# Conv phase: rescheduling of the normalisation scale, high-part and low-part steps for the next block across ScalarE and VectorE

A Trainium2 kernel in raw Bass, reviewed for correctness before it was run.

## The reference

~~~python
import jax, jax.numpy as jnp
from jax import lax
import numpy as np
D_MODEL = 1024
BATCH = 1
SEQ = 4096
DEPTH = 1
CHUNK = 64
D_MIX = D_MODEL
D_RWKV = D_MIX // 2
HEAD_DIM = 64
N_HEADS_RWKV = D_RWKV // HEAD_DIM
D_CONV = D_MIX - D_RWKV
CONV_WIDTH = 31
DECAY_LORA = 64
AAA_LORA = 64
MV_LORA = 32
N_SHIFT = 4 * D_RWKV + DECAY_LORA + AAA_LORA
N_IN = N_SHIFT + 3 * D_CONV
RMS_EPS = 1e-6
GN_EPS = 64e-5
LN_EPS = 1e-5
kernel_name = 'hybrid_rwkv7_conformer_conv_trunk'
def rmsnorm(x, g):
    xf = x.astype(jnp.float32)
    y = xf * lax.rsqrt(jnp.mean(xf * xf, axis=-1, keepdims=True) + RMS_EPS)
    return (y * g.astype(jnp.float32)).astype(x.dtype)
def layer_norm(x, g, b):
    xf = x.astype(jnp.float32)
    mu = jnp.mean(xf, axis=-1, keepdims=True)
    var = jnp.mean(jnp.square(xf - mu), axis=-1, keepdims=True)
    y = (xf - mu) * lax.rsqrt(var + LN_EPS) * g.astype(jnp.float32) + b.astype(jnp.float32)
    return y.astype(x.dtype)
def group_norm_heads(o, g, b):
    mu = jnp.mean(o, axis=-1, keepdims=True)
    var = jnp.mean(jnp.square(o - mu), axis=-1, keepdims=True)
    return (o - mu) * lax.rsqrt(var + GN_EPS) * g.astype(jnp.float32) + b.astype(jnp.float32)
def token_shift(p, mu):
    prev = jnp.pad(p, ((0, 0), (1, 0), (0, 0)))[:, :-1]
    return p + (prev - p) * mu
def split_heads(t):
    B, S, _ = t.shape
    return t.reshape(B, S, N_HEADS_RWKV, HEAD_DIM)
def wkv7_scan(r, w, k, v, kk, a):
    B, S, H, N = r.shape
    def step(state, inp):
        r_t, w_t, k_t, v_t, kk_t, a_t = inp
        sa = jnp.einsum('bhvk,bhk->bhv', state, -kk_t)
        state = (state * w_t[:, :, None, :]
                 + sa[..., None] * (kk_t * a_t)[:, :, None, :]
                 + v_t[..., None] * k_t[:, :, None, :])
        y = jnp.einsum('bhvk,bhk->bhv', state, r_t)
        return state, y
    xs = tuple(jnp.moveaxis(t.astype(jnp.float32), 1, 0) for t in (r, w, k, v, kk, a))
    s0 = jnp.zeros((B, H, N, N), jnp.float32)
    _, ys = lax.scan(step, s0, xs)
    return jnp.moveaxis(ys, 0, 1)
def causal_depthwise_conv(x, w, b):
    K, C = w.shape
    out = lax.conv_general_dilated(
        x, w[:, None, :].astype(x.dtype), window_strides=(1,), padding=[(K - 1, 0)],
        dimension_numbers=('NWC', 'WIO', 'NWC'), feature_group_count=C)
    return out + b
def setup_inputs(seed: int = 0) -> dict:
    key = jax.random.key(seed)
    ks = jax.random.split(key, 24)
    f32 = jnp.float32
    nrm = lambda k, shape, s: jax.random.normal(k, shape, f32) * s
    L, Lv = DEPTH, DEPTH - 1
    return {
        'x': nrm(ks[0], (BATCH, SEQ, D_MODEL), 1.0),
        'pre_g': 1.0 + nrm(ks[1], (L, D_MODEL), 0.05),
        'post_g': 1.0 + nrm(ks[2], (L, D_MODEL), 0.05),
        'w_in': nrm(ks[3], (L, D_MODEL, N_IN), D_MODEL ** -0.5),
        'mu_shift': jax.random.uniform(ks[4], (L, N_SHIFT), f32),
        'w0': jax.random.uniform(ks[5], (L, D_RWKV), f32, -5.0, 0.0),
        'w_up': nrm(ks[6], (L, DECAY_LORA, D_RWKV), 0.5 * DECAY_LORA ** -0.5),
        'a0': nrm(ks[7], (L, D_RWKV), 0.1),
        'a_up': nrm(ks[8], (L, AAA_LORA, D_RWKV), AAA_LORA ** -0.5),
        'v0': nrm(ks[9], (Lv, D_RWKV), 0.1),
        'v_down': nrm(ks[10], (Lv, D_RWKV, MV_LORA), D_RWKV ** -0.5),
        'v_up': nrm(ks[11], (Lv, MV_LORA, D_RWKV), MV_LORA ** -0.5),
        'k_k': 0.85 + nrm(ks[12], (L, D_RWKV), 0.05),
        'k_a': 1.0 + nrm(ks[13], (L, D_RWKV), 0.05),
        'r_k': nrm(ks[14], (L, N_HEADS_RWKV, HEAD_DIM), 0.1),
        'gn_g': 1.0 + nrm(ks[15], (L, D_RWKV), 0.05),
        'gn_b': nrm(ks[16], (L, D_RWKV), 0.01),
        'dw_w': nrm(ks[17], (L, CONV_WIDTH, D_CONV), CONV_WIDTH ** -0.5),
        'dw_b': nrm(ks[18], (L, D_CONV), 0.01),
        'ln_g': 1.0 + nrm(ks[19], (L, D_CONV), 0.05),
        'ln_b': nrm(ks[20], (L, D_CONV), 0.01),
        'w_out': nrm(ks[21], (L, D_MIX, D_MODEL), D_MIX ** -0.5),
    }
def reference(x, pre_g, post_g, w_in, mu_shift, w0, w_up, a0, a_up, v0, v_down, v_up,
              k_k, k_a, r_k, gn_g, gn_b, dw_w, dw_b, ln_g, ln_b, w_out):
    B, S, _ = x.shape
    H, N = N_HEADS_RWKV, HEAD_DIM
    v_first = None
    for l in range(DEPTH):
        h = rmsnorm(x, pre_g[l])
        p = h @ w_in[l]
        ps = token_shift(p[..., :N_SHIFT], mu_shift[l])
        r, k, v, z_r = (ps[..., i * D_RWKV:(i + 1) * D_RWKV] for i in range(4))
        wd = ps[..., 4 * D_RWKV:4 * D_RWKV + DECAY_LORA]
        ad = ps[..., 4 * D_RWKV + DECAY_LORA:]
        w_log = -jax.nn.softplus(-(w0[l] + jnp.tanh(wd) @ w_up[l])) - 0.5
        decay = jnp.exp(-jnp.exp(w_log.astype(jnp.float32)))
        a = jax.nn.sigmoid(a0[l] + ad @ a_up[l])
        if l == 0:
            v_first = v
        else:
            nu = jax.nn.sigmoid(v0[l - 1] + (v @ v_down[l - 1]) @ v_up[l - 1])
            v = v + (v_first - v) * nu
        kk = split_heads(k * k_k[l]).astype(jnp.float32)
        kk = kk * lax.rsqrt(jnp.maximum(jnp.sum(kk * kk, axis=-1, keepdims=True), 1e-24))
        k = k * (1.0 + (a - 1.0) * k_a[l])
        rh, kh, vh = split_heads(r), split_heads(k), split_heads(v)
        o = wkv7_scan(rh, split_heads(decay), kh, vh, kk, split_heads(a))
        o = group_norm_heads(o, gn_g[l].reshape(H, N), gn_b[l].reshape(H, N))
        o = o + jnp.sum(rh * kh * r_k[l], axis=-1, keepdims=True).astype(jnp.float32) * vh.astype(jnp.float32)
        y_rwkv = o.reshape(B, S, D_RWKV).astype(x.dtype) * jax.nn.silu(z_r)
        pc = p[..., N_SHIFT:]
        u, gt, z_c = (pc[..., i * D_CONV:(i + 1) * D_CONV] for i in range(3))
        c = causal_depthwise_conv(u * jax.nn.sigmoid(gt), dw_w[l], dw_b[l])
        c = layer_norm(c, ln_g[l], ln_b[l])
        y_conv = jax.nn.silu(c) * jax.nn.silu(z_c)
        out = jnp.concatenate([y_rwkv, y_conv], axis=-1) @ w_out[l]
        x = x + rmsnorm(out, post_g[l])
    return x
_drawn_inputs = setup_inputs
def setup_inputs(seed=0):
    import zlib
    import numpy as np
    out = dict(_drawn_inputs(seed))
    spreads = {}
    factors = {'w_up': 3.283, 'gn_b': 8.0, 'dw_b': 7.358, 'ln_b': 8.0}
    for name, (base, spread) in spreads.items():
        noise = np.random.default_rng([zlib.crc32(name.encode()), seed]).standard_normal(out[name].shape)
        drawn = base * np.exp(spread * noise) if base else spread * noise
        out[name] = __import__('jax').numpy.asarray(drawn.astype(out[name].dtype))
    for name, factor in factors.items():
        out[name] = (out[name] * factor).astype(out[name].dtype)
    return out
~~~

## The kernel before

This version passed the check below.

Parts that the change does not touch are left out, as marked.

~~~python
import math
from contextlib import ExitStack
import numpy as np
import concourse.bass as bass
from concourse import mybir
from concourse.alu_op_type import AluOpType as ALU
F32 = mybir.dt.float32
F32R = mybir.dt.float32r
F16 = mybir.dt.float16
I32 = mybir.dt.int32
ACT = mybir.ActivationFunctionType
AX = mybir.AxisListType.X
RMAX = bass.bass_isa.ReduceOp.max
P = 128
SEQ, D = 4096, 1024
DR = 512
DC = 512
NP = DR // P
HD = 64
NH = DR // HD
CH = 64
TAPS = 31
HALO = TAPS - 1
LORA = 64
NSH = 4 * DR + 2 * LORA
NU = NSH // P
NIN = NSH + 3 * DC
KB = D // P
TB = 512
NB = SEQ // TB
TT = 128
JT = TB // TT
RB = 256
NRB = SEQ // RB
RJ = RB // TT
NT = SEQ // TT
KAPPA = float(np.exp(-0.5))
H_SCALE = 1024.0
W_TOP = 16384.0
RMS_EPS, GN_EPS, LN_EPS = 1e-6, 64e-5, 1e-5
CREDIT = 1
LEVELS = (2, 4, 8, 16, 32)
# ... lines 43 to 87 left out
W_STAGES = 5
def weights_phase(nc, w_in, pre_g, whi_r, wlo_r, whi_c, wlo_c, unscale):
    with ExitStack() as ctx:
        sb = lambda name, shape, dt=F32: ctx.enter_context(nc.sbuf_tensor(name, shape, dt))
        sem = lambda name: ctx.enter_context(nc.semaphore(name))
# ... lines 93 to 113 left out
        def _(sp):
            with nc.allow_non_contiguous_dma("64 columns of one number"):
                sp.dma_start(gcol[:], pre_g.rearrange("a (k p) -> p (a k)", p=P)).then_inc(g_loaded, 16)
            for n, (kb, stage) in enumerate(loads):
                if n >= W_STAGES:
                    sp.wait_ge(w_freed, n - W_STAGES + 1 if n < KB else n + 1)
                sp.dma_start(wbuf[:, stage, :], w_in[0, kb * P:(kb + 1) * P, :]).then_inc(w_loaded[stage], 16)
        @block.gpsimd
# ... lines 122 to 150 left out
        def _(act):
            act.wait_ge(gs_ready, 1)
            for n, (kb, stage) in enumerate(splits):
                if n >= W_STAGES:
                    act.wait_ge(w_loaded[stage], 16 * loads_of(stage, KB + n - W_STAGES + 1))
                for hi, cs in ((whi_r, slice(0, NSH)), (whi_c, slice(NSH, NIN))):
                    act.activation(hi[:, kb, :], wbuf[:, stage, cs], ACT.Copy,
                                   scale=gs[:, kb:kb + 1]).then_inc(hi_done, 1)
CONV_CONSTS = ["ident", "mean"]
UNIT_ORDER = [("gate", 0), ("value", 0)]
# ... lines 161 to 163 left out
def conv_phase(nc, shapes, x, dw_w, dw_b, ln_g, ln_b, whi, wlo, unscale, ht_dram, y_dram):
    cst, load_shapes = shapes
    with ExitStack() as ctx:
        sb = lambda name, shape, dt=F32: ctx.enter_context(nc.sbuf_tensor(name, shape, dt))
        ps = lambda name, shape, dt=F32: ctx.enter_context(nc.psum_tensor(name, shape, dt))
        sem = lambda name: ctx.enter_context(nc.semaphore(name))
        xt = sb("c_x", [P, JT, D])
        hh = sb("c_h_hi", [P, D], F16)
        hl = sb("c_h_lo", [P, D], F16)
        ht = sb("c_hT", [P, 2, KB, TB], F16)
        ident16 = sb("c_ident16", [P, P], F16)
        ss = sb("c_ss", [P, JT])
        rs = sb("c_rs", [P, JT])
        rt = sb("c_rt", [P, JT])
        G = sb("c_glu", [P, NP, HALO + TB])
        acc = sb("c_acc", [P, 2, NP, TB])
# ... lines 180 to 182 left out
        tn = sb("c_tanh_n", [P, 2, TB])
        wcv = sb("c_w", [P, NP, TAPS])
        cols = sb("c_cols", [P, 3, NP])
        half = sb("c_half", [P, 3])
# ... lines 187 to 192 left out
        ss_ready = sem("c_ss_ready")
        rs_ready = sem("c_rs_ready")
        hi_ready = sem("c_hi_ready")
        lo_ready = sem("c_lo_ready")
        tp_filled, tp_drained = sem("c_tp_filled"), sem("c_tp_drained")
        ht_stored = sem("c_hT_stored")
        pj_filled = sem("c_pj_filled")
# ... lines 200 to 217 left out
        block = ctx.enter_context(nc.Block())
        x_v = x[0].rearrange("(n j p) d -> n p j d", p=P, j=JT)
        def unit_filled(i, kind, b):
            return CREDIT + i * 3 * NP + UNIT_ORDER.index((kind, b)) + 1
# ... lines 222 to 230 left out
        def _(sp):
            for credited in (ss_ready, rs_ready, hi_ready, lo_ready, tp_filled, tp_drained, ht_stored, pj_filled,
                             gate_ready, glu_ready, tz_ready, sz_ready, acc_ready, halo_kept, mean_filled, cen_ready,
                             sq_ready, sq_used, std_ready, n_ready, aff_ready, tn_ready, y_ready, y_stored):
                sp.sem_inc(credited, CREDIT)
            load_shapes(sp, c_loaded)
            with nc.allow_non_contiguous_dma("small constants"):
                for b in range(NP):
                    sp.dma_start(wcv[:, b, :], dw_w[0, :, b * P:(b + 1) * P].rearrange("t p -> p t")).then_inc(c_loaded, 16)
                for k, c in enumerate((dw_b, ln_g, ln_b)):
                    sp.dma_start(cols[:, k, :], c.rearrange("a (b p) -> p (a b)", p=P)).then_inc(c_loaded, 16)
            def first():
                sp.dma_start(xt[:], x_v[0]).then_inc(x_loaded, 16)
            def store_y(i, buf):
                sp.wait_ge(y_ready, CREDIT + i * NP)
                sp.dma_start(y_dram[:, bass.ds((i - 1) * TB, TB)].rearrange("(b p) t -> p b t", p=P),
                             acc[:, 1 - buf]).then_inc(y_stored, 16)
            def step(i, buf, has_last, has_next):
                sp.wait_ge(tp_drained, CREDIT + i * 8 + 8)
                for b in range(TB // RB):
                    sp.dma_start(ht_dram[i * (TB // RB) + b], ht[:, :, :, b * RB:(b + 1) * RB]).then_inc(ht_stored, 16)
                if has_next:
                    sp.wait_ge(lo_ready, CREDIT + i * JT + JT)
                    sp.wait_ge(hi_ready, CREDIT + i * JT + JT)
                    sp.dma_start(xt[:], x_v[i + 1]).then_inc(x_loaded, 16)
                if has_last:
                    store_y(i, buf)
            run(sp, step, first, store_y)
            sp.wait_ge(y_stored, CREDIT + NB * 16)
            sp.wait_ge(ht_stored, CREDIT + NB * 32)
        @block.scalar
        def _(act):
            ch = Chain(act, ech)
            act.wait_ge(setup, 2)
            def squares(i):
                act.wait_ge(x_loaded, i * 16 + 16)
                act.wait_ge(tp_filled, CREDIT + i * 8)
                for j in range(JT):
                    last = act.activation(hh[:], xt[:, j, :], ACT.Square, accum_out=ss[:, j:j + 1])
                    if j < JT - 1:
                        ch.link(last)
                last.then_inc(ss_ready, 1)
                ch.restart()
                act.wait_ge(ss_ready, CREDIT + i + 1)
            def parts(i):
                act.wait_ge(rs_ready, CREDIT + i + 1)
                def high(j):
                    act.wait_ge(tp_filled, CREDIT + (i * 8 + 2 * j - 1 if j else i * 8))
                    if j:
                        act.wait_ge(lo_ready, CREDIT + i * JT + j)
                    act.activation(hh[:], xt[:, j, :], ACT.Copy, scale=rs[:, j:j + 1]).then_inc(hi_ready, 1)
                high(0)
                act.wait_ge(ht_stored, CREDIT + i * 32)
                act.wait_ge(pj_filled, CREDIT + i * 12)
                for j in range(JT):
                    for part in range(2):
                        act.wait_ge(tp_filled, CREDIT + i * 8 + 2 * j + part + 1)
                        act.activation(ht[:, part, :, j * P:(j + 1) * P], tp[part][:], ACT.Copy).then_inc(tp_drained, 1)
                        if part == 0 and j < JT - 1:
                            high(j + 1)
            def first():
                squares(0)
                parts(0)
            def variance(i, buf):
                for q in range(NP):
                    act.wait_ge(cen_ready, CREDIT + (i - 1) * NP + q + 1)
                    act.wait_ge(sq_used, CREDIT + ((i - 1) * NP + q - 1 if q else (i - 1) * NP))
                    act.activation(sq[:, q % 2, :], acc[:, 1 - buf, q, :], ACT.Square).then_inc(sq_ready, 1)
                act.wait_ge(sq_used, CREDIT + i * NP)
                act.activation(pvar[:], pvar[:], ACT.Sqrt, bias=half[:, 2:3]).then_inc(std_ready, 1)
            def affine(i, buf):
                for q in range(NP):
                    a = acc[:, 1 - buf, q, :]
                    act.wait_ge(n_ready, CREDIT + (i - 1) * NP + q + 1)
                    act.activation(a, a, ACT.Identity, scale=cols[:, 1, q:q + 1], bias=cols[:, 2, q:q + 1]).then_inc(aff_ready, 1)
            def gates(i, buf):
                for q in range(NP):
                    act.wait_ge(aff_ready, CREDIT + (i - 1) * NP + q + 1)
                    act.wait_ge(y_ready, CREDIT + ((i - 1) * NP + q - 1 if q else (i - 1) * NP))
                    act.activation(tn[:, q % 2, :], acc[:, 1 - buf, q, :], ACT.Tanh, scale=0.5).then_inc(tn_ready, 1)
            def step(i, buf, has_last, has_next):
                for kind, b in UNIT_ORDER:
                    if kind == "gate":
                        act.wait_ge(pj_filled, unit_filled(i, kind, b))
                        act.wait_ge(halo_kept, CREDIT + i * NP + b)
                        act.activation(G[:, b, HALO:], pj[0][:], ACT.Tanh, scale=half[:, 0:1]).then_inc(gate_ready, 1)
                        if b == 3 and has_last:
                            gates(i, buf)
                    if kind == "z":
                        act.wait_ge(pj_filled, unit_filled(i, kind, b))
                        act.activation(sz[:, buf, b, :], pz[b % 2][:], ACT.Tanh, scale=half[:, 0:1]).then_inc(tz_ready, 1)
                        if b == 0 and has_last:
                            variance(i, buf)
                        if b == 1 and has_last:
                            affine(i, buf)
                        if b == 1 and has_next:
                            squares(i + 1)
                if has_next:
                    parts(i + 1)
            def last(i, buf):
                variance(i, buf)
                affine(i, buf)
                gates(i, buf)
            run(act, step, first, last)
        @block.vector
        def _(v):
            ch = Chain(v, vch)
            v.wait_ge(c_loaded, 16 * (NP + 3 + len(CONV_CONSTS)))
            ch.link(v.tensor_copy(ident16[:], cst("ident")))
            ch.link(v.tensor_scalar(half[:, 0:1], unscale, 0.5, None, ALU.mult))
            ch.link(v.tensor_scalar(half[:, 1:2], unscale, 0.25, None, ALU.mult))
            ch.link(v.memset(half[:, 2:3], LN_EPS))
            v.tensor_scalar(wcv[:], wcv[:], half[:, 0:1], None, ALU.mult).then_inc(setup, 1)
            v.memset(G[:], 0.0).then_inc(setup, 1)
            v.wait_ge(setup, 2)
            ch.restart()
            def scales(i):
                v.wait_ge(ss_ready, CREDIT + i + 1)
                v.wait_ge(hi_ready, CREDIT + i * JT)
                ch.link(v.tensor_scalar(rt[:], ss[:], 1.0 / D, RMS_EPS, ALU.mult, ALU.add))
                rsqrt_small(v, ch, rt[:], rs[:], ss[:])
                v.tensor_scalar(rs[:], rs[:], H_SCALE, None, ALU.mult).then_inc(rs_ready, 1)
            def low(i, j):
                v.wait_ge(hi_ready, CREDIT + i * JT + j + 1)
                v.wait_ge(tp_filled, CREDIT + i * 8 + 2 * j)
                v.scalar_tensor_tensor(hl[:], xt[:, j, :], rs[:, j:j + 1], hh[:], ALU.mult,
                                       ALU.subtract).then_inc(lo_ready, 1)
            def first():
                scales(0)
                for j in range(JT):
                    low(0, j)
                ch.restart()
            def centre(i, buf):
                v.wait_ge(mean_filled, CREDIT + i)
                for q in range(NP):
                    a = acc[:, 1 - buf, q, :]
                    v.tensor_tensor(a, a, pmean[:], ALU.subtract).then_inc(cen_ready, 1)
            def normalise(i, buf):
                v.wait_ge(std_ready, CREDIT + i)
                ch.link(v.reciprocal(pvar[:], pvar[:]))
                for q in range(NP):
                    a = acc[:, 1 - buf, q, :]
                    v.wait_ge(sq_ready, CREDIT + (i - 1) * NP + q + 1)
                    v.tensor_tensor(a, a, pvar[:], ALU.mult).then_inc(n_ready, 1)
            def gated(i, buf):
                for q in range(NP):
                    v.wait_ge(tn_ready, CREDIT + (i - 1) * NP + q + 1)
                    tq, a = tn[:, q % 2, :], acc[:, 1 - buf, q, :]
                    ch.link(v.scalar_tensor_tensor(tq, tq, 1.0, a, ALU.add, ALU.mult))
                    v.scalar_tensor_tensor(a, tq, half[:, 1:2], sz[:, 1 - buf, q, :], ALU.mult, ALU.mult).then_inc(y_ready, 1)
            def step(i, buf, has_last, has_next):
                for b in range(NP):
                    g = G[:, b, HALO:]
                    v.wait_ge(pj_filled, unit_filled(i, "value", b))
                    v.wait_ge(gate_ready, CREDIT + i * NP + b + 1)
                    v.scalar_tensor_tensor(g, g, 1.0, pj[1][:], ALU.add, ALU.mult).then_inc(glu_ready, 1)
                    if b == 0 and has_last:
                        v.wait_ge(y_stored, CREDIT + (i - 1) * 16)
                    if b == NP - 2 and has_next:
                        scales(i + 1)
                    v.wait_ge(glu_ready, CREDIT + i * NP + b + 1)
                    a = acc[:, buf, b, :]
                    marks = [ch.mark(v.tensor_scalar(a, G[:, b, 0:TB], wcv[:, b, 0:1], cols[:, 0, b:b + 1],
                                                     ALU.mult, ALU.add)),
                             ch.mark(v.tensor_scalar(odd[:], G[:, b, 1:1 + TB], wcv[:, b, 1:2], None, ALU.mult))]
                    for t in range(2, TAPS):
                        o = a if t % 2 == 0 else odd[:]
                        ch.wait(marks[t % 2])
                        marks[t % 2] = ch.mark(v.scalar_tensor_tensor(o, G[:, b, t:t + TB], wcv[:, b, t:t + 1], o,
                                                                      ALU.mult, ALU.add))
                        if b == NP - 1 and has_next and t % 5 == 3 and t // 5 < JT:
                            low(i + 1, t // 5)
                    ch.wait(max(marks))
                    v.tensor_tensor(a, a, odd[:], ALU.add).then_inc(acc_ready, 1)
                    v.wait_ge(acc_ready, CREDIT + i * NP + b + 1)
                    v.tensor_copy(G[:, b, 0:HALO], G[:, b, TB:TB + HALO]).then_inc(halo_kept, 1)
                    ch.restart()
                    if has_last:
                        (centre, normalise, gated, lambda *_: None)[b](i, buf)
                    v.wait_ge(tz_ready, CREDIT + i * NP + b + 1)
                    z = sz[:, buf, b, :]
                    v.scalar_tensor_tensor(z, z, 1.0, pz[b % 2][:], ALU.add, ALU.mult).then_inc(sz_ready, 1)
                ch.restart()
            def last(i, buf):
                centre(i, buf)
                normalise(i, buf)
                gated(i, buf)
            run(v, step, first, last)
        @block.tensor
        def _(pe):
            pe.wait_ge(setup, 2)
            def transposes(i):
                for j in range(JT):
                    for part, (ready, src) in enumerate(((hi_ready, hh), (lo_ready, hl))):
                        pe.wait_ge(ready, CREDIT + i * JT + j + 1)
                        pe.wait_ge(tp_drained, CREDIT + (i * 8 + 2 * j + part - 1 if j else i * 8))
                        for kb in range(KB):
                            last = pe.transpose(tp[part][:, kb, :], src[:, kb * P:(kb + 1) * P], ident16[:])
                        last.then_inc(tp_filled, 1)
            def mean(i, buf):
                pe.wait_ge(acc_ready, CREDIT + i * NP)
                for q in range(NP):
                    last = pe.matmul(pmean[:], cst("mean"), acc[:, 1 - buf, q, :], start=q == 0, stop=q == NP - 1)
                last.then_inc(mean_filled, 1)
            def variance(i):
                for q in range(NP):
                    pe.wait_ge(sq_ready, CREDIT + (i - 1) * NP + q + 1)
                    pe.matmul(pvar[:], cst("mean"), sq[:, q % 2, :], start=q == 0, stop=q == NP - 1).then_inc(sq_used, 1)
            def step(i, buf, has_last, has_next):
                pe.wait_ge(tp_drained, CREDIT + i * 8 + 8)
                for kind, b in UNIT_ORDER:
# ... lines 442 to 447 left out
                    project(pe, out[:], whi, wlo, (ht[:, 0], ht[:, 1]), n * NP + b).then_inc(pj_filled, 1)
                    if (kind, b) == ("value", 0) and has_last:
                        mean(i, buf)
                    if (kind, b) == ("z", 0) and has_last:
                        variance(i)
                if has_next:
                    transposes(i + 1)
            def last(i, buf):
# ... lines 456 to 458 left out
def project_steps(pe, out, whi, wlo, ht, unit):
    cols = slice(unit * P, (unit + 1) * P)
    for kb in range(KB):
        for n, (w, part) in enumerate(((whi, 0), (whi, 1), (wlo, 0))):
            yield pe.matmul(out, w[:, kb, cols], ht[part][:, kb, :], start=kb == 0 and n == 0,
                            stop=kb == KB - 1 and n == 2)
def project(pe, out, whi, wlo, ht, unit):
    for last in project_steps(pe, out, whi, wlo, ht, unit):
# ... lines 467 to 479 left out
USES = tile_uses()
ORDER = {name: n for n, (name, _) in enumerate(USES)}
RING = 6
PER_BANK = [len(USES[b::RING]) for b in range(RING)]
DRAINS = [sum(d for n, (_, d) in enumerate(USES) if n % RING == b) for b in range(RING)]
GROUP_NORM = ("norm0", "norm1", "norm2")
def fill_plan():
    shares = {"lora_w": 0, "lora_a": 6, "kk_sum": 14, "cum": 16, "kk_scale": 12, "bonus": 18, "bkT": 4, "avT": 5, "aa": 6,
              "ut": 5, "q": 1.5, "d": 1.5, "t": 1.5, "akv": 3, "x": 7, "rm": 4, "sy": 4, "norm": 30, "yT": 0}
    points = [name for name, _ in USES[:-1]] + list(GROUP_NORM) + [USES[-1][0]]
    kind = lambda name: name if name in shares else name.rstrip("0123456789_")
    return [(name, shares[kind(name)]) for name in points]
FILL = fill_plan()
LORA_AT = (NU - 1) // RJ
def unit_at(o):
    return o if o < LORA_AT else NU - 1 if o == LORA_AT else o - 1
def units_of(j):
    return list(range(0, LORA_AT) if j == 0 else range(LORA_AT, NU))
def steps_due(j, name):
    total, share, by_then = len(units_of(j)) * 24, sum(w for _, w in FILL), 0
# ... lines 500 to 523 left out
RWKV_CONSTS = ["ident", "tri", "pair0", "mask_r", "mask_a", "heads", "sel2"] + [f"level{b}" for b in LEVELS]
def rwkv_phase(nc, shapes, inp, whi, wlo, unscale, ht_dram, y_dram):
    cst, load_shapes = shapes
    with ExitStack() as ctx:
        sb = lambda name, shape, dt=F32: ctx.enter_context(nc.sbuf_tensor(name, shape, dt))
        ps = lambda name, shape, dt=F32: ctx.enter_context(nc.psum_tensor(name, shape, dt))
        sem = lambda name: ctx.enter_context(nc.semaphore(name))
# ... lines 531 to 538 left out
        W = sb("r_W", [P, NP * 2, CH + 1])
        Wi = sb("r_Winv", [P, NP * 2, CH])
        bonv = sb("r_bonus", [P, NP, TT])
        BK = sb("r_BK", [P, NP * 2, 2 * CH])
        RAV = sb("r_RAV", [P, NP * 2, 3 * CH])
        FB = sb("r_FB", [P, 2, NP, 4 * HD])
        AkT = sb("r_AkT", [P, 2, NH, CH])
        XA = sb("r_XA", [P, NH, 2 * HD])
        XG = sb("r_XG", [P, 2, NH, 2 * HD])
        LT = sb("r_LT", [P, NH, TT])
        U = sb("r_U", [P, NH, TT])
        UT = sb("r_UT", [P, NH, TT])
        Q = sb("r_Q", [P, NH, TT])
# ... lines 552 to 555 left out
        RM = sb("r_RM", [P, 2, NP, 2 * HD])
        S = sb("r_S", [P, NP, HD])
        Y = sb("r_Y", [P, NP, 2, HD])
# ... lines 559 to 613 left out
        def _(sp):
# ... lines 615 to 619 left out
            with nc.allow_non_contiguous_dma("small constants"):
                for k, name in enumerate(("a0", "k_k", "k_a", "r_k", "gn_g", "gn_b")):
                    src = inp[name].rearrange("a h d -> a (h d)") if name == "r_k" else inp[name]
                    sp.dma_start(vec[:, k, :], src.rearrange("a (b p) -> p (a b)", p=P)).then_inc(c_loaded, 16)
                sp.dma_start(mu[:], inp["mu_shift"].rearrange("a (b p) -> p (a b)", p=P)).then_inc(c_loaded, 16)
# ... lines 625 to 644 left out
        def _(act):
            ch = Chain(act, ech)
            def drain_unit(n, o):
                b, u = o % 2, unit_at(o)
                act.wait_ge(shifted, CREDIT + (n * NU + o - 1 if o else n * NU))
                act.activation(raw[:, b, 0:1], carry[:, u:u + 1], ACT.Copy)
                act.wait_ge(pj_filled[b], CREDIT + pj_count(n, o) + 1)
                act.activation(raw[:, b, 1:], pj[b][:], ACT.Copy, scale=unscale)
                act.activation(keep[:, b, :], pj[b][:], ACT.Copy, scale=mq[:, u:u + 1]).then_inc(pj_drained[b], 1)
            def lora_tanh(n):
                act.wait_ge(shifted, CREDIT + n * NU + LORA_AT + 1)
                act.activation(lora[0:LORA, :], lora[0:LORA, :], ACT.Tanh).then_inc(lora_ready, 1)
            def squares(i, j):
                for p in range(NP):
                    last = act.activation(sq[:, p, :], part(1, i, j)[:, p, :], ACT.Square, scale=vec[:, 1, p:p + 1])
                last.then_inc(sq_ready, 1)
            def tile(i, j, beside):
                t = Tile(i, j, filled, drained)
                todo = units_of(j) if beside else []
                taken = [0]
                def hook(name):
                    while taken[0] < len(todo) and steps_due(j, name) >= 24 * (taken[0] + 1):
                        o = todo[taken[0]]
                        drain_unit(i + 1, o)
# ... lines 669 to 672 left out
                t.wait_drained(act, "lora_w")
                act.activation(lw[:], lw[:], ACT.Tanh, scale=0.5).then_inc(tw_ready, 1)
                t.wait_filled(act, "lora_a")
                for p in range(NP):
                    last = act.activation(la[:, p, :], heads4("lora_a")[:, p, :], ACT.Tanh, scale=0.5,
                                          bias=vec[:, 0, p:p + 1])
                    if p == 0:
                        act.wait_ge(tw_ready, CREDIT + t.count(1, 1))
                        act.activation(lw[:], lw[:], ACT.Copy, scale=-KAPPA / 2, bias=-KAPPA / 2).then_inc(ld_ready, 1)
                t.drained(last, "lora_a")
                t.wait_drained(act, "lora_a")
                act.wait_ge(y_ready, CREDIT + t.count(1, 0))
                for p in range(NP):
                    last = act.activation(t1[:, p, :], la[:, p, :], ACT.Identity, scale=vec[:, 2, p:p + 1],
                                          bias=omk[:, p:p + 1])
                last.then_inc(ta_ready, 1)
                act.wait_ge(ta_ready, CREDIT + t.count(2, 1))
                act.activation(la[:], la[:], ACT.Copy, scale=0.5, bias=0.5).then_inc(ta_ready, 1)
                act.activation(RAV[:, :, 2 * CH:].rearrange("p (a c) t -> p a c t", c=2),
                               part(2, i, j).rearrange("p a (c t) -> p a c t", c=2), ACT.Copy).then_inc(v_ready, 1)
                t.wait_filled(act, "cum")
                act.activation(W[:, :, 1:], chunks("cum"), ACT.Exp)
                t.drained(act.activation(Wi[:], chunks("cum"), ACT.Exp, scale=-1.0), "cum")
                act.activation(sz[:], part(3, i, j), ACT.Tanh, scale=0.5).then_inc(tz_ready, 1)
                hook("bonus")
                for c in range(2):
                    t.wait_filled(act, f"avT{c}")
                    t.drained(act.activation(by_pair(XG[CH:, c, :, HD:]),
                                             heads4(f"avT{c}")[CH:].rearrange("p a (g d) -> p a g d", g=2), ACT.Copy), f"avT{c}")
                for c in range(2):
                    t.wait_filled(act, f"bkT{c}")
                    src = heads4(f"bkT{c}").rearrange("p a (h d) -> p a h d", h=2)
                    t.drained(act.activation(FB[:, c].rearrange("p a (h d) -> p a h d", h=4)[:, :, 0:4:3, :], src,
                                             ACT.Copy), f"bkT{c}")
                for g in range(2):
                    last = act.activation(block_cols(UT, g, 1, 0), cst("ident").rearrange("p (n two) -> p two n", two=2)
                                          [:, 0].unsqueeze(1).unsqueeze(3).to_broadcast([P, 4, CH, 1]), ACT.Copy)
                last.then_inc(ui_ready, 1)
                hook("aa3")
                for g in range(2):
                    t.wait_filled(act, f"ut{g}")
                    t.drained(act.activation(U[:, 4 * g:4 * g + 4, :], heads4(f"ut{g}"), ACT.Copy), f"ut{g}")
                for b in LEVELS:
                    for g in range(2):
                        t.wait_filled(act, f"q{b}_{g}")
                        t.drained(act.activation(block_cols(Q, g, b, 1), zero[:, 0:1].unsqueeze(2).unsqueeze(3).to_broadcast(
                            [P, 4, CH // b, b]), ACT.Copy), f"q{b}_{g}")
                    hook(f"d{b}_0")
                    for g in range(2 if b != LEVELS[-1] else 0):
                        t.wait_filled(act, f"t{b}_{g}")
                        t.drained(act.activation(block_cols(U, g, b, 0), block_cols(heads4(f"t{b}_{g}"), 0, b, 0),
                                                 ACT.Copy), f"t{b}_{g}")
                t.wait_filled(act, "akv")
                t.drained(act.activation(XA[:, :, HD:], heads8("akv"), ACT.Copy), "akv")
                for g in range(2):
                    t.wait_filled(act, f"x{g}")
                    t.drained(act.activation(XG[0:CH, 0, 4 * g:4 * g + 4, :], heads4(f"x{g}")[0:CH], ACT.Copy), f"x{g}")
                hook("rm1")
                for c in range(2):
                    for g in range(2):
                        rows = slice((1 - g) * CH, (2 - g) * CH)
                        t.wait_filled(act, f"sy{c}_{g}")
                        t.drained(act.activation(Y[c * CH:(c + 1) * CH, :, g, :], heads8(f"sy{c}_{g}")[rows, 0:NP],
                                                 ACT.Copy), f"sy{c}_{g}")
                hook("sy1_1")
                act.wait_ge(yc_ready, CREDIT + t.count(1, 1))
# ... lines 739 to 748 left out
                for p in range(NP):
                    last = act.activation(yg[:, p, :], heads4("yT")[:, p, :], ACT.Identity, scale=vec[:, 4, p:p + 1],
                                          bias=vec[:, 5, p:p + 1])
                t.drained(last, "yT")
# ... lines 753 to 765 left out
        def _(v):
            ch = Chain(v, vch)
            MUL, ADD = ALU.mult, ALU.add
# ... lines 769 to 773 left out
            def shift_unit(n, o):
                b, u = o % 2, unit_at(o)
                v.wait_ge(pj_drained[b], CREDIT + pj_count(n, o) + 1)
                dst = lora[:] if u == NU - 1 else mix[:, u, bass.ds((n % 2) * RB, RB)]
                v.tensor_copy(carry[:, u:u + 1], raw[:, b, RB:])
                v.scalar_tensor_tensor(dst, raw[:, b, 0:RB], mu[:, u:u + 1], keep[:, b, :], MUL,
# ... lines 780 to 785 left out
            def tile(i, j, beside):
                t = Tile(i, j, filled, drained)
                todo = units_of(j) if beside else []
                taken = [0]
                def hook(name):
                    while taken[0] < len(todo) and steps_due(j, name) >= 24 * (taken[0] + 1):
                        shift_unit(i + 1, todo[taken[0]])
                        taken[0] += 1
# ... lines 794 to 925 left out
        def _(pe):
# ... lines 927 to 937 left out
            def tile(i, j, beside):
                t = Tile(i, j, filled, drained)
                steps = (s for u in (units_of(j) if beside else []) for s in unit_steps(i + 1, u))
                issued = [0]
                def end(name, last):
                    t.filled(last, name)
                    fill(name)
                def fill(name):
                    while issued[0] < steps_due(j, name) and beside:
                        next(steps)
                        issued[0] += 1
# ... lines 949 to 1083 left out
STAGES = 4
DRAINED_CREDIT = 2
def out_phase(nc, x, w_out, post_g, y_dram, out):
    with ExitStack() as ctx:
        sb = lambda name, shape, dt=F32: ctx.enter_context(nc.sbuf_tensor(name, shape, dt))
        ps = lambda name, shape, dt=F32: ctx.enter_context(nc.psum_tensor(name, shape, dt))
        sem = lambda name: ctx.enter_context(nc.semaphore(name))
# ... lines 1091 to 1095 left out
        ylo = sb("o_y_lo", [P, 2, KB, TT], F32R)
        xt = sb("o_x", [P, 2, D])
        ot = sb("o_out", [P, 2, D])
        junk = sb("o_junk", [P, D])
# ... lines 1100 to 1146 left out
        def _(pool):
            with pool.Fori(0, NT // 2) as pair:
                i = pair * 2
                for u in range(2):
                    pool.wait_ge(ready, CREDIT + i * 2)
                    pool.dma_start(xt[:, u, :], x[0, bass.ts(i + u, TT), :]).then_inc(x_loaded[u], 16)
        @block.scalar
        def _(act):
            def high(pair, t, u):
                act.wait_ge(y_loaded, pair * 16 + 16)
                if not (isinstance(t, int) and t == 0):
                    act.wait_ge(drained, DRAINED_CREDIT + t - 1)
                act.activation(yhi[:, u], tokens(pair, u), ACT.Copy).then_inc(y_hi, 1)
            for kb in range(KB):
                act.wait_ge(w_loaded[kb % STAGES], 16 * (kb // STAGES + 1))
                act.activation(whi[:, kb, :], wst[:, kb % STAGES], ACT.Copy).then_inc(w_hi, 1)
                if kb == 0:
                    high(0, 0, 0)
            act.wait_ge(setup, 1)
            def root(t, u):
# ... lines 1167 to 1169 left out
                act.wait_ge(squared, CREDIT + t + 1)
                act.activation(ss[:, 1:2], ss[:, 0:1], ACT.Sqrt, scale=1.0 / D, bias=eps[:]).then_inc(rooted, 1)
            with act.Fori(0, NT // 2 - 1) as pair:
                high(pair, pair * 2 + 1, 1)
                root(pair * 2, 0)
                high(pair + 1, pair * 2 + 2, 0)
                root(pair * 2 + 1, 1)
            high(NT // 2 - 1, NT - 1, 1)
            root(NT - 2, 0)
            root(NT - 1, 1)
        @block.vector
        def _(v):
            ch = Chain(v, vch)
            v.memset(eps[:], RMS_EPS).then_inc(setup, 1)
            def low(pair, t, u):
                v.wait_ge(y_hi, CREDIT + t + 1)
                v.tensor_tensor(ylo[:, u], tokens(pair, u), yhi[:, u].bitcast(F32), ALU.subtract).then_inc(y_lo, 1)
            for kb in range(KB):
# ... lines 1188 to 1190 left out
                if kb == 0:
                    low(0, 0, 0)
            v.wait_ge(g_loaded, 16)
            def finish(t, u):
# ... lines 1195 to 1206 left out
                for c in range(2):
                    cs = slice(c * 512, (c + 1) * 512)
                    v.tensor_tensor(ot[:, u, cs], ot[:, u, cs], xt[:, u, cs], ALU.add).then_inc(ready, 1)
            with v.Fori(0, NT // 2 - 1) as pair:
                low(pair, pair * 2 + 1, 1)
                finish(pair * 2, 0)
                low(pair + 1, pair * 2 + 2, 0)
                finish(pair * 2 + 1, 1)
            low(NT // 2 - 1, NT - 1, 1)
            finish(NT - 2, 0)
            finish(NT - 1, 1)
# ... lines 1218 to 1236 left out
def hybrid_kernel(nc, inp, consts, place, out):
    ht_dram = nc.dram_tensor("hT_blocks", [NRB, P, 2, KB, RB], F16, kind="Internal").ap()
    y_dram = nc.dram_tensor("mixed_T", [D, SEQ], F32, kind="Internal").ap()
    def shape_tile(ctx, names):
        width = sum(place[name][1] for name in names)
        ct = ctx.enter_context(nc.sbuf_tensor("shape_consts_" + names[-1], [P, width], F32))
# ... lines 1243 to 1252 left out
    with ExitStack() as rw:
        unscale_t = rw.enter_context(nc.sbuf_tensor("unscale", [P, 1], F32))
        whi_r = rw.enter_context(nc.sbuf_tensor("w_rwkv_hi", [P, KB, NSH], F16))
        wlo_r = rw.enter_context(nc.sbuf_tensor("w_rwkv_lo", [P, KB, NSH], F16))
        with ExitStack() as cv:
            cst = shape_tile(cv, CONV_CONSTS)
            whi_c = cv.enter_context(nc.sbuf_tensor("w_conv_hi", [P, KB, 3 * DC], F16))
            wlo_c = cv.enter_context(nc.sbuf_tensor("w_conv_lo", [P, KB, 3 * DC], F16))
# ... lines 1261 to 1266 left out
_INS = ["x", "pre_g", "post_g", "w_in", "mu_shift", "w0", "w_up", "a0", "a_up", "k_k", "k_a", "r_k", "gn_g", "gn_b",
        "dw_w", "dw_b", "ln_g", "ln_b", "w_out"]
def kernel(**inputs):
# ... lines 1270 to 1273 left out
    for name in _INS:
        a = np.ascontiguousarray(inputs[name])
        arrays[f"in_{name}"] = a
        aps[name] = nc.dram_tensor(f"in_{name}", a.shape, mybir.dt.from_np(a.dtype), kind="ExternalInput").ap()
    consts, place = shape_constants()
    arrays["in_consts"] = consts
    cap = nc.dram_tensor("in_consts", consts.shape, F32, kind="ExternalInput").ap()
    out = nc.dram_tensor("out_x", [1, SEQ, D], F32, kind="ExternalOutput").ap()
# ... lines 1282 to 1285 left out
~~~

## The change

The conv phase prepares the next block's normalised activations, as an fp16 high and low part, while the current block is still being convolved. The change hoists `high` out of `parts`, so that ScalarE issues the next block's first high part just after the last gate unit rather than after every projection unit. On VectorE, `scales` moves into the middle of the third channel group's tap loop, where the sums of squares should already be there. The four `low` calls are spread at every fourth tap of the last group, so the transposes of the next block can begin sooner.

~~~diff
--- before.py
+++ after.py
@@ -271,26 +271,27 @@
                         ch.link(last)
                 last.then_inc(ss_ready, 1)
                 ch.restart()
                 act.wait_ge(ss_ready, CREDIT + i + 1)
+            def high(i, j):
+                if j == 0:
+                    act.wait_ge(rs_ready, CREDIT + i + 1)
+                act.wait_ge(tp_filled, CREDIT + (i * 8 + 2 * j - 1 if j else i * 8))
+                if j:
+                    act.wait_ge(lo_ready, CREDIT + i * JT + j)
+                act.activation(hh[:], xt[:, j, :], ACT.Copy, scale=rs[:, j:j + 1]).then_inc(hi_ready, 1)
             def parts(i):
-                act.wait_ge(rs_ready, CREDIT + i + 1)
-                def high(j):
-                    act.wait_ge(tp_filled, CREDIT + (i * 8 + 2 * j - 1 if j else i * 8))
-                    if j:
-                        act.wait_ge(lo_ready, CREDIT + i * JT + j)
-                    act.activation(hh[:], xt[:, j, :], ACT.Copy, scale=rs[:, j:j + 1]).then_inc(hi_ready, 1)
-                high(0)
                 act.wait_ge(ht_stored, CREDIT + i * 32)
                 act.wait_ge(pj_filled, CREDIT + i * 12)
                 for j in range(JT):
                     for part in range(2):
                         act.wait_ge(tp_filled, CREDIT + i * 8 + 2 * j + part + 1)
                         act.activation(ht[:, part, :, j * P:(j + 1) * P], tp[part][:], ACT.Copy).then_inc(tp_drained, 1)
                         if part == 0 and j < JT - 1:
-                            high(j + 1)
+                            high(i, j + 1)
             def first():
                 squares(0)
+                high(0, 0)
                 parts(0)
             def variance(i, buf):
                 for q in range(NP):
                     act.wait_ge(cen_ready, CREDIT + (i - 1) * NP + q + 1)
@@ -313,8 +314,10 @@
                     if kind == "gate":
                         act.wait_ge(pj_filled, unit_filled(i, kind, b))
                         act.wait_ge(halo_kept, CREDIT + i * NP + b)
                         act.activation(G[:, b, HALO:], pj[0][:], ACT.Tanh, scale=half[:, 0:1]).then_inc(gate_ready, 1)
+                        if b == 3 and has_next:
+                            high(i + 1, 0)
                         if b == 3 and has_last:
                             gates(i, buf)
                     if kind == "z":
                         act.wait_ge(pj_filled, unit_filled(i, kind, b))
@@ -385,10 +388,8 @@
                     v.wait_ge(gate_ready, CREDIT + i * NP + b + 1)
                     v.scalar_tensor_tensor(g, g, 1.0, pj[1][:], ALU.add, ALU.mult).then_inc(glu_ready, 1)
                     if b == 0 and has_last:
                         v.wait_ge(y_stored, CREDIT + (i - 1) * 16)
-                    if b == NP - 2 and has_next:
-                        scales(i + 1)
                     v.wait_ge(glu_ready, CREDIT + i * NP + b + 1)
                     a = acc[:, buf, b, :]
                     marks = [ch.mark(v.tensor_scalar(a, G[:, b, 0:TB], wcv[:, b, 0:1], cols[:, 0, b:b + 1],
                                                      ALU.mult, ALU.add)),
@@ -397,10 +398,12 @@
                         o = a if t % 2 == 0 else odd[:]
                         ch.wait(marks[t % 2])
                         marks[t % 2] = ch.mark(v.scalar_tensor_tensor(o, G[:, b, t:t + TB], wcv[:, b, t:t + 1], o,
                                                                       ALU.mult, ALU.add))
-                        if b == NP - 1 and has_next and t % 5 == 3 and t // 5 < JT:
-                            low(i + 1, t // 5)
+                        if b == NP - 2 and has_next and t == TAPS // 2:
+                            scales(i + 1)
+                        if b == NP - 1 and has_next and t % 4 == 2 and t // 4 < JT:
+                            low(i + 1, t // 4)
                     ch.wait(max(marks))
                     v.tensor_tensor(a, a, odd[:], ALU.add).then_inc(acc_ready, 1)
                     v.wait_ge(acc_ready, CREDIT + i * NP + b + 1)
                     v.tensor_copy(G[:, b, 0:HALO], G[:, b, TB:TB + HALO]).then_inc(halo_kept, 1)
~~~

## The check

The check is the build for the chip, then a run in the instruction-level simulator with its race detector on. The run must end, and the outputs must be finite and agree with the reference within bounds. The ways it can end:

A. it passes
B. a data race: two accesses to the same memory (SBUF, PSUM or DRAM) that nothing orders, a PSUM bank conflict among them
C. a semaphore race: a wait that different increments can meet, or an increment or clear that is not ordered with a wait and can change what the wait sees
D. deadlock or hang: instructions wait on each other for ever, whether the build finds the cycle, the simulator stops, or the run times out
E. NaN or inf turns up in an output or on the way
F. wrong values: finite, but they differ from the reference by more than the check allows
G. a read of memory that was never written or still holds another tile's data, or an access out of bounds
H. the build refuses the kernel: no space, an operand or instruction that the hardware rules do not allow, or a check of the builder such as low-precision accumulation
I. the chip stops the program with an error

## The review, before the run

**Deadlock, the main risk of moving waits.** VectorE now waits for `ss_ready >= CREDIT+i+2` inside group 2, at `t == TAPS // 2` (15). ScalarE raises it in `squares(i + 1)`, after unit z1. The part of `UNIT_ORDER` that places z1 is not shown, but its position is forced. VectorE ends group 1 by waiting `tz_ready` for z1, before it reaches group 2's halo copy. The gate for group 3 waits `halo_kept >= CREDIT+i*NP+3`, which needs that copy. So z1 and `squares` precede gate 3.

By the same wait, `scales(i+1)` is issued before group 2's halo copy, ahead of ScalarE's new `high(i + 1, 0)`. Its wait on `rs_ready` cannot close a cycle. `tp_filled >= CREDIT+(i+1)*8` is met by `transposes(i)`, which PE runs before step i.

`gates(i, buf)` follows `high` and waits for `y_ready` from `gated` at the end of group 2. From ScalarE `gated` waits only for `tn_ready`, and `scales(i+1)`, which `high` needs, stands before `gated` on VectorE.

**Lows.** `t % 4 == 2 and t // 4 < JT` selects t = 2, 6, 10, 14, giving j = 0..3 once each. Low 0 needs `hi_ready` at (i+1)*4+1, now available after gate 3. Lows 1 to 3 need `parts(i+1)`, after z3. VectorE may stall in group 3 at t = 6. The old version already stalled at t = 3 for low 0, behind all the units and `parts`, so PE and ScalarE can reach `parts` meanwhile.

**`hi_ready` counts.** `first` issues `high(0,0)` and `parts(0)` issues j = 1..3, giving 4. Each step with `has_next` issues one at gate 3 and three in `parts(i+1)`, giving 4. The last step issues none. Apart from SP's credit, all increments come from ScalarE in order. SP's wait for i*JT+JT cannot be confused by the early increment: that increment needs x of block i+1, which SP loads after the wait.

**`hh`.** Its old readers are `transposes(i)` (the `tp_filled` wait) and `low(i,3)`. SP loads x only after `lo_ready`, and `squares` waits `x_loaded`. The scratch write by `squares` is closed by its final `ss_ready` wait. For j >= 1, `lo_ready` and `tp_filled` protect it as before.

**`hl`.** `low` still waits `tp_filled` at (i+1)*8+2j.

**`rs`, `rt`, `ss`.** `scales(i+1)` still waits `hi_ready >= CREDIT+(i+1)*JT`, so block i's highs have read `rs`. The lows of block i finish before the `xt` reload for block i+1, on which `ss_ready` depends. `low(i+1,0)` gets the new `rs` through `rs_ready`, then `high`, then `hi_ready`. `squares(i+2)` overwrites `ss` in the next step, after `high(i+1,0)` waited `rs_ready`.

**`xt`.** The reload still waits for all four `hi_ready` and `lo_ready` counts of the block.

**PSUM and `ht`.** `parts` keeps its `ht_stored` and `pj_filled` waits ahead of the first `ht` write. No bank gets a new accessor.

**Least trusted: `scales` inside the marked tap chain.** At t = 15, `marks` holds the values for t = 14 and t = 15. `ch.link` calls then push the counter further. At t = 16, `ch.wait(marks[0])` asks for a count already passed, which `wait_ge` meets. Increments are VectorE's own in order, and the total before `ch.restart()` is unchanged. This breaks only if the hidden `rsqrt_small` restarts the chain, leaving stale marks above the reset counter. `first()` calls `ch.restart()` itself after `scales(0)`, and its lows add no links, which suggests that `scales` leaves the chain running.

**Build and numerics.** `high` is defined before its uses and j is always a Python integer. No shape, dtype or allocation changes. The arithmetic is the same, so no values move.

Chances: A 93%, B 2%, C 1%, D 2%, E 0.3%, F 0.7%, G 0.4%, H 0.5%, I 0.1%.
Forecast: A.

## The result

The version passed the check.

## Which parts matter

Each of these was run through the same check:

- the change without its part at lines 317 to 317 (from `if b == 3 and has_last:`) of the kernel before: deadlocked ("DeadlockException: Deadlock detected! / simulate(): machine quiescent with 6 timeline(s) still parked — deadlock: /   core 0 I-1169: parked on SemWait { wait: SyncWait { sync_type: semaphore, id: 116, ant_name: Some("c_hi_ready"), wait_mode: sem_ge_imm, wait_value: Some(6), wait_reg: None }, receive_overhead_ns: 11 }")

## Why

**The moved `high(i + 1, 0)` is needed where it stands.** `parts` no longer issues the first high part, so the call under `if b == 3 and has_next:` is its only source after block 0. The run without it deadlocked. Its printed wait is `c_hi_ready` at 6, which is `CREDIT + 1 * JT + 0 + 1`. Block 0 leaves the semaphore at 5: `high(0, 0)` and the three highs in `parts(0)`, plus the credit.

Two waits in the code shown have that value: `low(1, 0)` on VectorE and the first transpose of block 1 on PE. The message does not say which one I-1169 is. On ScalarE, `high(1, 1)` would also raise the count to 6. It stands behind `act.wait_ge(tp_filled, CREDIT + i * 8 + 2 * j + part + 1)`, here 10. PE raises that only after its first transposes of block 1, whose wait for `hi_ready` stands before them. So ScalarE waits for PE and PE for ScalarE.

**Where `scales` sits against `high` and `gates`.** ScalarE's order at gate 3 is the `halo_kept` wait, then `high(i + 1, 0)`, which waits for `rs_ready`, then `gates`. VectorE's order in group 2 is `scales(i + 1)` at t = 15, then the halo copy, then `gated`, which waits for `tn_ready` from `gates`. Gate 3 asks for `halo_kept` at `CREDIT + i * NP + 3`, which that copy supplies. So `scales` has already been issued when ScalarE reaches `high`.

Had `scales` been moved into group 3, then in steps with both `has_last` and `has_next` VectorE would stop in `gated` for `tn_ready`. ScalarE would stop in `high` for `rs_ready`, with `gates` still behind it. That slip is worked from the code, not run.

**`scales` against `squares`.** VectorE passes the `tz_ready` wait for b = 1 before it enters group 2, so z1's tanh must precede gate 3 on ScalarE. `squares(i + 1)` follows z1 in the same branch, so `ss_ready` will come.

**The counts.** `t % 4 == 2 and t // 4 < JT` picks t = 2, 6, 10, 14 and j = 0 to 3; t = 18 gives 4 and is excluded. Each block makes four `hi_ready` and four `lo_ready` increments. A predicate that missed one j would leave SP's wait at `CREDIT + i * JT + JT` short (not run).

**`hh` written earlier.** `high(i + 1, 0)` follows `squares(i + 1)` on the same engine, and `act.wait_ge(ss_ready, CREDIT + i + 1)` closes the scratch writes. Older PE reads are closed by the `tp_filled` wait, and `low(i, 3)` by `lo_ready`, the reload of `xt` and `x_loaded`. No ScalarE line between gate 3 and `parts(i + 1)` writes `hh`. The next high waits for both `tp_filled` and `lo_ready`.

**`rs` rewritten.** `scales` keeps `v.wait_ge(hi_ready, CREDIT + i * JT)`, so block i's highs have read the old scale. Block i's lows finished before the reload that `ss_ready` depends on.

**The tap chain.** `scales` adds links between the marks of t = 15 and the wait at t = 16. That wait asks for an earlier count. If the chain were restarted in between, the marks could be stale.

**Not settled.** `Chain`, `rsqrt_small` and some PE waits are left out of the listing. The pass shows that they fit together, but not by which line. The new places for `scales` and for the lows were not run apart from the rest, and no time was measured.

## On a chip

The simulator pass does not show that the new order is faster on a chip. The Trainium skill's page "VectorE: DVE Perf Modes" says that the drain after a VectorE instruction does not make a read of its output by the next one safe, and names a semaphore between them as one remedy, so `scales` inside the tap loop rests on the chain's waits there too. No chip run is shown.

## The review in hindsight

The forecast of a pass was right. The deciding step was placing both engines in code order: "`scales(i+1)` is issued before group 2's halo copy, ahead of ScalarE's new `high(i + 1, 0)`". That rules out a cycle between `high` and `scales`.

The count "Each step with `has_next` issues one at gate 3 and three in `parts(i+1)`, giving 4" also agrees with the run that left out the gate-3 call. That run stopped on `c_hi_ready` at 6, the first value that call supplies.

The review rightly kept its least trust for `scales` inside the marked chain, where the deciding code is left out, and argued from `first()` rather than claiming proof. It did not say that moving `scales` one group later would close a cycle with `gates` and `gated`; that margin was worth stating.

## What to carry to other kernels

When a producing step is hoisted out of a routine, count its semaphore's increments per trip at the new place, since one missing increment can park the waiters for ever, as the run without the call shows. Look also at whether the next increment of that semaphore stands behind a wait that needs the missing one. For a moved wait, write both engines' orders side by side and check that the raising instruction comes before anything that waits on work behind the moved wait.
